# A change to a kernel

A Trainium2 kernel in Tile. Each change is traced through the code before it is run; then its result is given, and at the end why.

## The inputs

From the reference program:

~~~python
D_MODEL = 2048
BATCH = 1
SEQ = 256
DEPTH = 2
N_MIXERS = 2
NORM_EPS = 1e-6
SSD_EXPAND = 2
SSD_D_INNER = SSD_EXPAND * D_MODEL
SSD_HEAD_DIM = 64
SSD_N_HEADS = SSD_D_INNER // SSD_HEAD_DIM
SSD_N_GROUPS = 8
SSD_HEADS_PER_GROUP = SSD_N_HEADS // SSD_N_GROUPS
SSD_D_STATE = 128
SSD_CONV_WIDTH = 4
SSD_CHUNK = 128
SSD_CONV_DIM = SSD_D_INNER + 2 * SSD_N_GROUPS * SSD_D_STATE
SSD_IN_DIM = SSD_D_INNER + SSD_CONV_DIM + SSD_N_HEADS
DA_N_HEADS = 16
DA_HEAD_DIM = D_MODEL // DA_N_HEADS // 2
DA_V_DIM = 2 * DA_HEAD_DIM
Q_BLOCK = 128
D_FF = -(-8 * D_MODEL // (3 * 256)) * 256
kernel_name = "hybrid_ssd_diffattn_sandwich"
_drawn_inputs = setup_inputs
def setup_inputs(seed: int = 0) -> dict:
    key = jax.random.key(seed)
    ks = jax.random.split(key, 24)
    n_ssd = (DEPTH + 1) // 2
    n_att = DEPTH // 2
    f32 = jnp.float32
    def nrm(k, shape, scale):
        return jax.random.normal(k, shape, f32) * scale
    def gain(k, shape):
        return 1.0 + 0.02 * jax.random.normal(k, shape, f32)
    dt = jnp.exp(jax.random.uniform(ks[12], (n_ssd, SSD_N_HEADS), f32)
                 * (math.log(0.1) - math.log(0.001)) + math.log(0.001))
    return {
        "x": jax.random.normal(ks[0], (BATCH, SEQ, D_MODEL), f32),
        "norm_mix_pre": gain(ks[1], (DEPTH, D_MODEL)),
        "norm_mix_post": gain(ks[2], (DEPTH, D_MODEL)),
        "norm_ffn_pre": gain(ks[3], (DEPTH, D_MODEL)),
        "norm_ffn_post": gain(ks[4], (DEPTH, D_MODEL)),
        "ffn_w_gate": nrm(ks[5], (DEPTH, D_MODEL, D_FF), D_MODEL ** -0.5),
        "ffn_w_up": nrm(ks[6], (DEPTH, D_MODEL, D_FF), D_MODEL ** -0.5),
        "ffn_w_down": nrm(ks[7], (DEPTH, D_FF, D_MODEL), D_FF ** -0.5),
        "ssd_w_in": nrm(ks[8], (n_ssd, D_MODEL, SSD_IN_DIM), D_MODEL ** -0.5),
        "ssd_conv_w": nrm(ks[9], (n_ssd, SSD_CONV_WIDTH, SSD_CONV_DIM), SSD_CONV_WIDTH ** -0.5),
        "ssd_conv_b": nrm(ks[10], (n_ssd, SSD_CONV_DIM), 0.02),
        "ssd_dt_bias": dt + jnp.log(-jnp.expm1(-dt)),
        "ssd_a_log": jnp.log(jax.random.uniform(ks[11], (n_ssd, SSD_N_HEADS), f32, 1.0, 16.0)),
        "ssd_d": gain(ks[13], (n_ssd, SSD_N_HEADS)),
        "ssd_norm": gain(ks[14], (n_ssd, SSD_D_INNER)),
        "ssd_w_out": nrm(ks[15], (n_ssd, SSD_D_INNER, D_MODEL), SSD_D_INNER ** -0.5),
        "da_w_qkv": nrm(ks[16], (n_att, D_MODEL, 3 * D_MODEL), D_MODEL ** -0.5),
        "da_lambda_q1": nrm(ks[17], (n_att, DA_HEAD_DIM), 0.1),
        "da_lambda_k1": nrm(ks[18], (n_att, DA_HEAD_DIM), 0.1),
        "da_lambda_q2": nrm(ks[19], (n_att, DA_HEAD_DIM), 0.1),
        "da_lambda_k2": nrm(ks[20], (n_att, DA_HEAD_DIM), 0.1),
        "da_subln": gain(ks[21], (n_att, DA_V_DIM)),
        "da_w_out": nrm(ks[22], (n_att, D_MODEL, D_MODEL), D_MODEL ** -0.5),
    }
def setup_inputs(seed=0):
    import zlib
    import numpy as np
    out = dict(_drawn_inputs(seed))
    spreads = {}
    factors = {'norm_ffn_post': 3.293,
     'ssd_d': 10.078,
     'da_lambda_k1': 11.421,
     'da_lambda_q2': 4.13,
     'da_lambda_k2': 6.134,
     'da_subln': 40.672}
    for name, (base, spread) in spreads.items():
        noise = np.random.default_rng([zlib.crc32(name.encode()), seed]).standard_normal(out[name].shape)
        drawn = base * np.exp(spread * noise) if base else spread * noise
        out[name] = __import__('jax').numpy.asarray(drawn.astype(out[name].dtype))
    for name, factor in factors.items():
        out[name] = (out[name] * factor).astype(out[name].dtype)
    return out
~~~

## The kernel

This version passes the check below. Parts that the changes do not touch are left out, as marked.

~~~python
import math
from collections import deque
from contextlib import ExitStack
import concourse.bass as bass
import concourse.tile as tile
from concourse import mybir
from concourse._compat import with_exitstack
from concourse.masks import make_causal_mask, make_identity, make_upper_triangular
F32 = mybir.dt.float32
F32R = mybir.dt.float32r
AF = mybir.ActivationFunctionType
ALU = mybir.AluOpType
AX = mybir.AxisListType
P = 128
S = 256
NT = 2
D = 2048
KD = D // P
DI = 4096
NH = 64
FF = 5632
NFC = FF // 512
EPS = 1e-6
LAMBDA_INIT = 0.8 - 0.6 * math.exp(-0.3)
NEG = -1e30
WARM = 15
LAG = 4
LAG2 = 2
SEVEN = (2, 4, 6)
SEVEN_G = (2, 3, 4, 6)
SEVEN_F = (3, 2, 4, 6)
PARTS = [((10, 0, 1), (20, 0, 21, 1, 2, 3), {0: (21, 2), 2: (0, 21, 2)}),
# ... lines 33 to 35 left out
def trunk_kernel(ctx, tc, x_rows, x_cols, vec_cols, vec64, post_rows, lam_rows,
# ... lines 37 to 39 left out
    PSUM = bass.MemoryType.PSUM
    const = ctx.enter_context(tc.tile_pool(name="const", bufs=1))
    small = ctx.enter_context(tc.tile_pool(name="small", bufs=2))
    gapp = ctx.enter_context(tc.tile_pool(name="gapp", bufs=1))
    gap1 = gapp.tile([P, 8], F32, name="gap1")
    nc.gpsimd.memset(gap1, 0.0)
    mpool = ctx.enter_context(tc.tile_pool(name="mpool", bufs=2))
    actp = ctx.enter_context(tc.tile_pool(name="actp", bufs=8))
    rawp = ctx.enter_context(tc.tile_pool(name="rawp", bufs=3))
    ssd_ctx = ExitStack()
    hlA = ssd_ctx.enter_context(tc.tile_pool(name="hlA", bufs=4))
    accp = ctx.enter_context(tc.tile_pool(name="accp", bufs=4, space=PSUM))
    auxp = ctx.enter_context(tc.tile_pool(name="auxp", bufs=4, space=PSUM))
    dramp = ctx.enter_context(tc.tile_pool(name="dramp", bufs=1, space=bass.MemoryType.DRAM))
    def aux(name):
        return auxp.tile([P, 512], F32, tag="aux", name=name)
    ident = const.tile([P, P], F32, name="ident")
    make_identity(nc, ident)
    cols = const.tile([P, vec_cols.shape[1]], F32, name="cols")
    nc.scalar.dma_start(cols, vec_cols)
    o = 0
    def take(n):
        nonlocal o
        o += n
        return cols[:, o - n:o]
# ... lines 65 to 70 left out
    mhalf = const.tile([P, 1], F32, name="mhalf")
    nc.vector.memset(mhalf, -0.5)
    table = const.tile([P, 1], F32, name="table")
    nc.scalar.activation(table, mhalf, AF.Exp)
    def rstd_of(ss, n, name, eps=EPS):
        w = ss.shape[1]
        ms = small.tile([P, w], F32, tag=f"ms{w}", name=f"ms_{name}", bufs=4)
        nc.vector.tensor_scalar(ms, ss, 1.0 / n, eps, op0=ALU.mult, op1=ALU.add)
        r = small.tile([P, w], F32, tag=f"rs{w}", name=f"rs_{name}", bufs=6)
        e = mhalf if w == 1 else mhalf.to_broadcast([P, w])
        nc.gpsimd.tensor_tensor(r, ms, e, op=ALU.pow)
        return r
    gap0 = const.tile([P, 88], F32, name="gap0")
    nc.gpsimd.memset(gap0, 0.0)
    xT = [const.tile([P, 4, 2, S], F32R, name=f"xT{n}") for n in range(4)]
    xT_hi, xT_lo = [x[:, :, 0] for x in xT], [x[:, :, 1] for x in xT]
    def x_stat(kt, t):
        sl = slice(t * P, (t + 1) * P)
        return xT_hi[kt // 4][:, kt % 4, sl], xT_lo[kt // 4][:, kt % 4, sl]
# ... lines 90 to 93 left out
    def raw_tile():
        deep[1] += 1
        if deep[0] and deep[1] % 5 in (1, 3):
            return mpool.tile([P, 4, 512], F32, tag="m", name="rawm")
        return rawp.tile([P, 4, 512], F32, tag="raw", name="raw")
    def load(src):
        raw = rawp.tile([P, 4, 512], F32, tag="raw", name="raw")
        nc.sync.dma_start(raw, src)
        return raw
    def prep(raw, scale=None):
# ... lines 104 to 106 left out
        hi = hl[0].tile([P, w, 512], F32R, tag="hi", name=f"hi{i}")
        lo = hl[0].tile([P, w, 512], F32R, tag="lo", name=f"lo{i}")
# ... lines 109 to 117 left out
    def halves(src, scale=None, raw=None):
        raw = load(src) if raw is None else raw
        w = hl[1]
        for e in range(0, 4, w):
            hi, lo = prep(raw[:, e:e + w], scale and scale[e:e + w])
            for k in range(0, w, 2):
                yield hi[:, k:k + 2], lo[:, k:k + 2]
    deferred = []
    step_no = [0]
    def later(k, fn):
        at = step_no[0] + k
        i = len(deferred)
        while i and deferred[i - 1][0] > at:
            i -= 1
        deferred.insert(i, (at, fn))
    def tick():
        step_no[0] += 1
        while deferred and deferred[0][0] <= step_no[0]:
            deferred.pop(0)[1]()
    def lookup(dct, key):
        while key not in dct:
            deferred.pop(0)[1]()
        return dct[key]
    def flush(keep=0):
        while len(pending) > keep:
            pending.popleft()()
    def mv(blocks, stat, evac, lag, scale=None, loaded=(), cut=False):
        acc = {}
        last = 2 * len(blocks) - 1
        def run(i, t, hi, lo):
            if i == 0:
                acc[t] = accp.tile([P, 512], F32, tag="acc", name="acc")
# ... lines 150 to 152 left out
            for cs in (slice(0, 256), slice(256, 512)) if end else (slice(0, 512),):
                if end:
                    acc[t] = accp.tile([P, 512], F32, tag="acc", name="acc")
# ... lines 156 to 165 left out
        for b, src in enumerate(blocks):
            raw = loaded[b] if b < len(loaded) else None
            sc = scale(2 * b) + scale(2 * b + 1) if scale else None
            for i, (hi, lo) in enumerate(halves(src, sc, raw), 2 * b):
                run(i, 0, hi, lo)
                pending.append(lambda i=i, hi=hi, lo=lo: run(i, 1, hi, lo))
                flush(lag)
                tick()
    def mvs(jobs, order, stat, lag):
        acc = {}
        def run(job, i, t, hi, lo):
            blocks, evac = jobs[job]
            last = 2 * len(blocks) - 1
            if i == 0:
                acc[job, t] = accp.tile([P, 512], F32, tag="acc", name="acc")
            for j in range(2):
                xh, xl = stat(i, j, t)
                for q, (a, b) in enumerate(((xh, hi), (xh, lo), (xl, hi))):
                    nc.tensor.matmul(acc[job, t], a, b[:, j], start=(i == 0 and j == 0 and q == 0),
                                     stop=(i == last and j == 1 and q == 2))
            if i == last:
                evac(t, acc[job, t])
        for job, b in order:
            for i, (hi, lo) in enumerate(halves(jobs[job][0][b]), 2 * b):
                run(job, i, 0, hi, lo)
                pending.append(lambda job=job, i=i, hi=hi, lo=lo: run(job, i, 1, hi, lo))
                flush(lag)
                tick()
    def ws(blocks, evac):
        flush()
        acc = [accp.tile([P, 512], F32, tag="acc", name="acc") for _ in range(4)]
# ... lines 197 to 210 left out
    def pair(blocks, stat, seven, form, done):
# ... lines 212 to 214 left out
        def mm(k, st, hi, lo, last):
            first = k not in acc
            if first:
                acc[k] = (auxp.tile([P, 512], F32, tag="aux", name="cp") if isinstance(k, str) else
                          accp.tile([P, 512], F32, tag="acc", name="acc"))
            for q, (a, b) in enumerate(((st[0], hi), (st[0], lo), (st[1], hi))):
                nc.tensor.matmul(acc[k], a, b, start=first and q == 0, stop=last and q == 2)
        ss = {}
        for kp, src in enumerate(blocks):
# ... lines 224 to 226 left out
            if kp in seven:
                nc.gpsimd.dma_start(raw[:, 0:1], src[0][:, 1:2], accum_op=ALU.add)
            if kp not in seven:
                hi, lo = prep(raw)
                for t in range(NT):
                    for c, e in ((0, 2), (1, 0)):
                        for j in range(2):
                            mm((t, c), stat(kp, j, t), hi[:, e + j], lo[:, e + j], kp == end and j == 1)
                        if kp == end:
                            done(t, c, acc[(t, c)], ss)
                    tick()
                continue
            last = kp == seven[-1]
            hi, lo = prep(raw[:, 1:4])
            sh = hl[0].tile([P, 4, 512], F32R, tag="hi", name=f"sh{seq[0]}")
            sl = hl[0].tile([P, 4, 512], F32R, tag="lo", name=f"sl{seq[0]}")
            nc.vector.tensor_tensor(raw[:, 2], raw[:, 2], raw[:, 0], op=ALU.add)
            nc.scalar.copy(sh[:, 0], raw[:, 0])
            nc.scalar.copy(sh[:, 2], raw[:, 2])
            nc.vector.tensor_tensor(raw[:, 1], raw[:, 2], raw[:, 1], op=ALU.subtract)
            nc.scalar.copy(sh[:, 1], raw[:, 1])
            nc.vector.tensor_tensor(raw[:, 3], raw[:, 3], raw[:, 2], op=ALU.add)
            nc.scalar.copy(sh[:, 3], raw[:, 3])
            nc.vector.tensor_tensor(sl[:, 0:3], raw[:, 0:3], sh[:, 0:3].bitcast(F32), op=ALU.subtract)
            nc.vector.tensor_tensor(sl[:, 3], raw[:, 3], sh[:, 3].bitcast(F32), op=ALU.subtract)
            mm("p1", stat(kp, 0, 0), hi[:, 1], lo[:, 1], last)
            mm((0, 0), stat(kp, 1, 0), hi[:, 2], lo[:, 2], False)
            mm((0, 1), form(kp, 3), hi[:, 0], lo[:, 0], False)
            tick()
            mm("p6", form(kp, 2), sh[:, 2], sl[:, 2], last)
            mm("p5", form(kp, 1), sh[:, 1], sl[:, 1], last)
            mm("p7", form(kp, 0), sh[:, 0], sl[:, 0], last)
            mm((1, 0), stat(kp, 1, 1), sh[:, 3], sl[:, 3], False)
            tick()
            if last:
                s1, u, w, x = (t512(n) for n in ("s1", "su", "sw", "sx"))
                nc.scalar.copy(s1, acc["p1"])
                nc.vector.tensor_tensor(u, acc["p6"], s1, op=ALU.subtract)
                nc.vector.tensor_tensor(w, acc["p5"], u, op=ALU.add)
                nc.vector.tensor_tensor(u, acc["p7"], u, op=ALU.add)
                nc.vector.tensor_tensor(x, acc["p7"], w, op=ALU.add)
                ss.update({(0, 0): (s1, ALU.add), (0, 1): (w, ALU.add), (1, 0): (u, ALU.subtract), (1, 1): (x, ALU.add)})
    def split(dst_hi, dst_lo, src):
        nc.scalar.copy(dst_hi, src)
        nc.vector.tensor_tensor(dst_lo, src, dst_hi.bitcast(F32), op=ALU.subtract)
    def act_piece(src, name, scale=None):
        pt = aux(f"pt_{name}").rearrange("p (a b) -> p a b", a=4)
        for j in range(4):
            nc.tensor.transpose(pt[:, j], src[:, j * P:(j + 1) * P], ident)
        hi = actp.tile([P, 4, P], F32R, tag="acth", name=f"ah_{name}")
        lo = actp.tile([P, 4, P], F32R, tag="actl", name=f"al_{name}")
        if scale is None:
            split(hi, lo, pt)
        else:
            nc.scalar.activation(hi, pt, AF.Copy, scale=scale)
            nc.vector.scalar_tensor_tensor(lo, pt, scale, hi.bitcast(F32), op0=ALU.mult, op1=ALU.subtract)
        return hi, lo
    def row_sumsq(dst, src, junk):
        nc.scalar.activation(junk, src, AF.Square, accum_out=dst)
    def make_rstd_bc(dst, rs, diag):
        dgs = [diag() for _ in range(NT)]
        for t in range(NT):
            nc.gpsimd.tensor_scalar(dgs[t], ident, rs[t], None, op0=ALU.mult)
        def spread():
            pb = aux("pb")
            for t in range(NT):
                nc.tensor.matmul(pb[:, t * P:(t + 1) * P], ones, dgs[t], start=True, stop=True)
            nc.vector.tensor_copy(dst, pb[:, :S])
        return spread
    ones = const.tile([P, P], F32, name="ones")
    nc.gpsimd.memset(ones, 1.0)
    rstd_bc = const.tile([P, S], F32, name="rstd_bc")
    s4 = ssd_ctx.enter_context(tc.tile_pool(name="s4", bufs=5))
    s2 = ssd_ctx.enter_context(tc.tile_pool(name="s2", bufs=8))
    s1 = ssd_ctx.enter_context(tc.tile_pool(name="s1", bufs=2))
    pw_ = aux("pwarm")
    for _ in range(WARM):
        nc.tensor.matmul(pw_[:, :P], ones, ones, start=True, stop=True)
    z0_raw, xcs, xc_tiles = [], [], []
    for k2 in range(KD // 2):
        if k2 % 4 == 0:
            xc4 = mpool.tile([P, 4, 2, S], F32, tag="m", name="xc")
            xc_tiles.append(xc4)
        xcs.append(xc4[:, k2 % 4])
        nc.sync.dma_start(xcs[k2], x_cols[:, 2 * k2:2 * k2 + 2])
        if k2 < 6:
            if k2 % 2 == 0:
                z0_raw.append(rawp.tile([P, 4, 512], F32, tag="raw", name="raw"))
            ks = slice(k2 % 2 * 2, k2 % 2 * 2 + 2)
            nc.sync.dma_start(z0_raw[-1][:, ks], w_zxbc[0, k2 // 2][:, ks])
    x_made = set()
    def x_first(kt):
        if kt in x_made:
            return
        x_made.add(kt)
        xc = xcs[kt // 2][:, kt % 2]
        sc = pre_cols[0][:, kt:kt + 1]
        h = xT_hi[kt // 4][:, kt % 4]
        nc.scalar.activation(h, xc, AF.Copy, scale=sc)
        nc.vector.scalar_tensor_tensor(xT_lo[kt // 4][:, kt % 4], xc, sc, h.bitcast(F32),
                                       op0=ALU.mult, op1=ALU.subtract)
    def x_first_stat(i, j, t):
        x_first(2 * i + j)
        return x_stat(2 * i + j, t)
    dts = {}
    def dt_load():
        dts["raw"] = rawp.tile([P, KD, NH], F32, tag="raw", name="dtraw")
        nc.sync.dma_start(dts["raw"], w_dt)
    def dt_split():
        dts["hi"] = hlA.tile([P, KD, NH], F32R, tag="hi", name="dthi")
        dts["lo"] = hlA.tile([P, KD, NH], F32R, tag="lo", name="dtlo")
        split(dts["hi"], dts["lo"], dts["raw"])
    def dt_product():
        pdt = dts["p"] = accp.tile([P, 512], F32, tag="acc", name="pdt")
        for kt in range(KD):
            xh, xl = xT_hi[kt // 4][:, kt % 4], xT_lo[kt // 4][:, kt % 4]
            for q, (w, xx) in enumerate(((dts["hi"], xh), (dts["hi"], xl), (dts["lo"], xh))):
                nc.tensor.matmul(pdt[:NH, :S], w[:, kt], xx, start=(kt == 0 and q == 0),
                                 stop=(kt == KD - 1 and q == 2))
    rs0, rh0 = [], []
    def squares(e):
        q = xc_tiles[e].rearrange("p a e s -> p (a e s)")
        for k in (0, 1024):
            nc.scalar.activation(q[:, k:k + 1024], q[:, k:k + 1024], AF.Square)
        for w in (1024, 512):
            nc.vector.tensor_tensor(q[:, :w], q[:, :w], q[:, w:2 * w], op=ALU.add)
        return q
    def row_stats():
        for kt in range(KD):
            x_first(kt)
        qa, qb = sq[0], squares(1)
        nc.vector.tensor_tensor(qa[:, :512], qa[:, :512], qb[:, :512], op=ALU.add)
        nc.vector.tensor_tensor(qa[:, :S], qa[:, :S], qa[:, S:2 * S], op=ALU.add)
        pss = aux("pss")
        for t in range(NT):
            nc.tensor.matmul(pss[:, t:t + 1], qa[:, t * P:(t + 1) * P], ones[:, :1], start=True, stop=True)
        for t in range(NT):
            rs0.append(rstd_of(pss[:, t:t + 1], D, f"in{t}"))
            r = const.tile([P, 1], F32, name=f"rh0_{t}")
            nc.vector.tensor_scalar(r, rs0[t], 0.5, None, op0=ALU.mult)
            rh0.append(r)
    sq = []
    cwh = s1.tile([P, 48, 4], F32, tag="cwh", name="cwh", bufs=1)
    cbh = s1.tile([P, 48], F32, tag="cbh", name="cbh", bufs=1)
    def halve():
        nc.vector.tensor_scalar(cwh, conv_w, 0.5, None, op0=ALU.mult)
        nc.vector.tensor_scalar(cbh, conv_b, 0.5, None, op0=ALU.mult)
    tri = s1.tile([P, P], F32, tag="tri", name="tri", bufs=1)
    make_upper_triangular(nc, tri, 1.0, diag=True)
    v64 = s1.tile([NH, 2], F32, tag="v64", name="v64", bufs=1)
    nc.scalar.dma_start(v64, vec64)
    def ht(tag, name):
        return s1.tile([NH, S], F32, tag=tag, name=name, bufs=1)
    dt_tok = s1.tile([P, 2, NH], F32, tag="dt_tok", name="dt_tok", bufs=1)
    ac_tok = s1.tile([P, 2, NH], F32, tag="ac_tok", name="ac_tok", bufs=1)
    ex_tok = s1.tile([P, 2, NH], F32, tag="ex_tok", name="ex_tok", bufs=1)
    acum_d = dramp.tile([NH, S], F32, name="acum_d")
    dtr, ta, tb, tcx = ht("dtr", "dtr"), ht("ta", "ta"), ht("tb", "tb"), ht("tc", "tcx")
    def dt_chain():
        nc.vector.tensor_tensor(dtr, dts["p"][:NH, :S], rstd_bc[:NH], op=ALU.mult)
        nc.vector.tensor_scalar(dtr, dtr, v64[:, 0:1], None, op0=ALU.add)
        nc.vector.scalar_tensor_tensor(ta, dtr, -1.0, dtr, op0=ALU.mult, op1=ALU.max)
        nc.scalar.activation(ta, ta, AF.Exp, scale=-1.0)
        nc.vector.tensor_scalar(tb, ta, 2.0, None, op0=ALU.add)
        nc.vector.reciprocal(tb, tb)
        nc.vector.tensor_tensor(ta, ta, tb, op=ALU.mult)
        nc.vector.tensor_tensor(tb, ta, ta, op=ALU.mult)
        nc.vector.tensor_scalar(tcx, tb, 1.0 / 17, 1.0 / 15, op0=ALU.mult, op1=ALU.add)
        for k in (13, 11, 9, 7, 5, 3, 1):
            nc.vector.tensor_tensor(tcx, tcx, tb, op=ALU.mult)
            nc.vector.tensor_scalar(tcx, tcx, 1.0 / k, None, op0=ALU.add)
        nc.vector.tensor_tensor(tcx, tcx, ta, op=ALU.mult)
        nc.vector.tensor_scalar(dtr, dtr, 0.0, None, op0=ALU.max)
        nc.vector.scalar_tensor_tensor(dtr, tcx, 2.0, dtr, op0=ALU.mult, op1=ALU.add)
        aexp = s1.tile([NH, 1], F32, tag="aexp", name="aexp", bufs=1)
        nc.scalar.activation(aexp, v64[:, 1:2], AF.Exp)
        nc.vector.tensor_scalar(ta, dtr, aexp, -1.0, op0=ALU.mult, op1=ALU.mult)
        onesh = s1.tile([NH, P], F32, tag="onesh", name="onesh", bufs=1)
        nc.gpsimd.memset(onesh, 1.0)
        for c in range(2):
            cs = slice(c * P, (c + 1) * P)
            nc.vector.tensor_tensor_scan(tb[:, cs], onesh, ta[:, cs], 0.0, op0=ALU.mult, op1=ALU.add)
        nc.scalar.activation(tcx[:, :P], tb[:, :P], AF.Exp, scale=-1.0, bias=tb[:, P - 1:P])
        nc.scalar.activation(tcx[:, P:], tb[:, P:], AF.Exp)
        nc.sync.dma_start(acum_d, tb)
    def dt_token():
        pq = aux("pdt_tok")
        for k, (src, dst) in enumerate(((dtr, dt_tok), (tb, ac_tok), (tcx, ex_tok))):
            for c in range(2):
                sl = slice((k * 2 + c) * NH, (k * 2 + c + 1) * NH)
                nc.tensor.transpose(pq[:, sl], src[:, c * P:(c + 1) * P], ident[:NH, :NH])
        for k, dst in enumerate((dt_tok, ac_tok, ex_tok)):
            nc.vector.tensor_copy(dst, pq[:, k * 2 * NH:(k + 1) * 2 * NH].rearrange("p (c h) -> p c h", c=2))
    def conv_silu(ps, ch, dst):
        v = s1.tile([P, S], F32, tag="v", name="v", bufs=2)
        nc.scalar.activation(v, ps, AF.Identity, scale=cwh[:, ch, 3:4], bias=cbh[:, ch:ch + 1])
        for k in range(3):
            nc.vector.scalar_tensor_tensor(v[:, 3 - k:], ps[:, :S - 3 + k], cwh[:, ch, k:k + 1], v[:, 3 - k:],
                                           op0=ALU.mult, op1=ALU.add)
        th = s1.tile([P, S], F32, tag="th", name="th", bufs=2)
        nc.scalar.activation(th, v, AF.Tanh)
        nc.vector.scalar_tensor_tensor(dst, th, 1.0, v, op0=ALU.add, op1=ALU.mult)
    def conv_chunk(blocks, ch0, dst, then=None):
        xs, lows = {}, {}
        def conv():
            for ct in range(4):
                x = xs[ct]
                nc.vector.tensor_tensor(x, x, lows[ct], op=ALU.add)
                nc.vector.tensor_tensor(x, x, rstd_bc, op=ALU.mult)
                conv_silu(x, ch0 + ct, x)
        def evac(ct, ps, pl):
            if ct % 2 == 0:
                tk = s1.tile([P, 2, S], F32, tag="tk", name="tk")
                lows.update({ct + e: tk[:, e] for e in range(2)})
            xs[ct] = dst(ct)
            nc.scalar.copy(xs[ct], ps)
            nc.scalar.copy(lows[ct], pl)
            if ct == 3:
                later(1, conv)
                if then:
                    then()
        ws(blocks, evac)
    bT, cT = {}, {}
    def bc_chunk(which, half):
        def dst(ct):
            g = half * 4 + ct
            d = (bT, cT)[which][g] = s1.tile([P, S], F32, tag="bc", name="bc", bufs=8)
            return d
        conv_chunk([w_zxbc[16 + 2 * which + half, k] for k in range(4)], 32 + 8 * which + 4 * half, dst)
    ssd_act = {}
    def decay_load(g, c):
        mt = s4.tile([P, 8, P], F32, tag="s4", name="mt")
        nc.sync.dma_start(mt, acum_d[g * 8:g * 8 + 8, c * P:(c + 1) * P].partition_broadcast(P))
        return mt
    def decay(g, c, mt, cbm):
        for h in range(8):
            nc.scalar.activation(mt[:, h], mt[:, h], AF.Relu, scale=-1.0,
                                 bias=ac_tok[:, c, g * 8 + h:g * 8 + h + 1])
        nc.scalar.activation(mt, mt, AF.Exp, scale=-1.0)
        nc.vector.tensor_tensor(mt, mt, cbm[:, c].unsqueeze(1).to_broadcast([P, 8, P]), op=ALU.mult)
    def products_cb(g, st):
        pcb = aux("pcb")[:, :3 * P].rearrange("p (k q) -> p k q", k=3)
        nc.tensor.matmul(pcb[:, 0:2], bT[g][:, :P], cT[g], start=True, stop=True)
        nc.tensor.matmul(pcb[:, 2], bT[g][:, P:], cT[g][:, P:], start=True, stop=True)
        st["cbm"] = s1.tile([P, 2, P], F32, tag="cbm", name="cbm", bufs=1)
        nc.vector.tensor_tensor(st["cbm"], pcb[:, 0:3:2], tri.unsqueeze(1).to_broadcast([P, 2, P]), op=ALU.mult)
        st["cb"] = s1.tile([P, P], F32, tag="dg", name="cbx")
        nc.scalar.copy(st["cb"], pcb[:, 1])
    zs, ys, gated = {}, {}, {}
    def z_chunk(g, stat=lambda i, j, t: x_stat(2 * i + j, t), loaded=()):
        def z_evac(t, ps):
            z = zs[(t, g)] = s2.tile([P, 512], F32, tag="zs", name="zs", bufs=2)
            th = s2.tile([P, 512], F32, tag="t2", name="zth")
            nc.scalar.activation(th, ps, AF.Tanh, scale=rh0[t])
            nc.vector.scalar_tensor_tensor(z, th, 1.0, ps, op0=ALU.add, op1=ALU.mult)
            gate_group(g, t)
        mv([w_zxbc[g, k] for k in range(4)], stat, z_evac, 1, loaded=loaded)
    def x_chunk(g):
        st, mts = {}, {}
        def dst(ct):
            if ct == 0:
                st["x"] = s4.tile([P, 4, S], F32, tag="s4", name="xg")
            return st["x"][:, ct]
        later(4, lambda: mts.update({c: decay_load(g, c) for c in range(2)}))
        later(6, lambda: products_cb(g, st))
        for c in range(2):
            later(6 + c, lambda c=c: decay(g, c, mts[c], st["cbm"]))
        conv_chunk([w_zxbc[8 + g, k] for k in range(4)], g * 4, dst, lambda: scan_group(g, st, mts))
    def scan_group(g, st, mts):
        h8 = slice(g * 8, g * 8 + 8)
        xd = {}
        def tokens(c):
            xg = st["x"]
            px = aux("px")
            for j in range(4):
                nc.tensor.transpose(px[:, j * P:(j + 1) * P], xg[:, j, c * P:(c + 1) * P], ident)
            px3 = px.rearrange("p (h d) -> p h d", h=8)
            xdt = xd[c] = s2.tile([P, 8, 64], F32, tag="t2", name="xdt")
            nc.vector.tensor_tensor(xdt, px3, dt_tok[:, c, h8].unsqueeze(2).to_broadcast([P, 8, 64]), op=ALU.mult)
        def exb(c):
            return ex_tok[:, c, h8].unsqueeze(2).to_broadcast([P, 8, 64])
        def diag(c):
            py = st[("py", c)] = aux("py").rearrange("p (a l) -> p a l", a=4)
            for a in range(4):
                for e in range(2):
                    nc.tensor.matmul(py[e * 64:(e + 1) * 64, a], xd[c][:, 2 * a + e], mts[c][:, 2 * a + e],
                                     start=True, stop=True)
        def skip(c):
            xg, py = st["x"], st[("py", c)]
            yT = st[("yT", c)] = s2.tile([P, 4, P], F32, tag="t2", name="yT")
            for a in range(4):
                nc.vector.scalar_tensor_tensor(yT[:, a], xg[:, a, c * P:(c + 1) * P], dsk[:, g * 4 + a:g * 4 + a + 1],
                                               py[:, a], op0=ALU.mult, op1=ALU.add)
        def turn(c):
            pt = aux("pyt")
            for a in range(4):
                nc.tensor.transpose(pt[:, a * P:(a + 1) * P], st[("yT", c)][:, a], ident)
            y = s2.tile([P, 8, 64], F32, tag="t2", name="y")
            pt3 = pt.rearrange("p (h d) -> p h d", h=8)
            if c == 0:
                nc.scalar.copy(y, pt3)
            else:
                nc.vector.tensor_tensor(y, st["o"], pt3, op=ALU.add)
            ys[(c, g)] = y
            gate_group(g, c)
        def carry():
            nc.gpsimd.tensor_tensor(xd[0], xd[0], exb(0), op=ALU.mult)
        def off():
            pyo = aux("pyo")
            nc.tensor.matmul(pyo, st["cb"], xd[0].rearrange("p h d -> p (h d)"), start=True, stop=True)
            yo = st["o"] = s2.tile([P, 8, 64], F32, tag="t2", name="yo")
            nc.vector.tensor_tensor(yo, pyo.rearrange("p (h d) -> p h d", h=8), exb(1), op=ALU.mult)
        later(6, lambda: (tokens(0), tokens(1)))
        later(7, lambda: (diag(0), diag(1), skip(0), carry()))
        later(8, lambda: skip(1))
        later(10, lambda: (off(), turn(0), turn(1)))
    def gate_group(g, t):
        if (t, g) not in zs or (t, g) not in ys:
# ... lines 545 to 548 left out
        ss = small.tile([P, 1], F32, tag="ss1", name="ssg", bufs=3)
# ... lines 550 to 553 left out
        if t == NT - 1:
            later(5, lambda: ssd_act.update({(u, g): act_piece(gated[(u, g)], f"s{g}_{u}") for u in range(NT)}))
    m = {}
    def m_tile(t):
        mt = mpool.tile([P, 4, 512], F32, tag="m", name="m")
        for n in range(4):
            m[(t, n)] = mt[:, n]
        return mt
    xres, xr_of = {}, {}
    rstd = {}
    def norm_chain(t, ss4, last_mw, step, final, t512):
# ... lines 565 to 568 left out
            for cs in (slice(0, 256), slice(256, 512)) if final and n == 3 else (slice(0, 512),):
                nc.vector.scalar_tensor_tensor(xt[:, cs], mw[:, cs], rn, xt[:, cs], op0=ALU.mult, op1=ALU.add)
                if final:
                    (nc.scalar if n % 2 and not cs.start else nc.sync).dma_start(
                        out[t * P:(t + 1) * P, n * 512 + cs.start:n * 512 + cs.stop], xt[:, cs])
            if final:
                continue
            pt = aux("ptx")
            for j in range(4):
                nc.tensor.transpose(pt[:, j * P:(j + 1) * P], xt[:, j * P:(j + 1) * P], ident)
            for j in range(4):
                sl = slice(t * P, (t + 1) * P)
                sc = pre_cols[step + 1][:, 4 * n + j:4 * n + j + 1]
                pj = pt[:, j * P:(j + 1) * P]
                nc.scalar.activation(xT_hi[n][:, j, sl], pj, AF.Copy, scale=sc)
                nc.vector.scalar_tensor_tensor(xT_lo[n][:, j, sl], pj, sc, xT_hi[n][:, j, sl].bitcast(F32),
                                               op0=ALU.mult, op1=ALU.subtract)
        def stats():
            st = small.tile([P, 4], F32, tag="ss4", name="ss_x", bufs=3)
            for n in range(4):
                row_sumsq(st[:, n:n + 1], xres[(t, n)], t512("junk"))
            s1_ = small.tile([P, 1], F32, tag="ss1", name="ssx", bufs=3)
            nc.vector.tensor_reduce(s1_, st, axis=AX.X, op=ALU.add)
            rstd[(step, t)] = rstd_of(s1_, D, f"pre{step}_{t}")
        if not final:
            later(5, stats)
    def out_proj(w, first, last, acts, kgs, step, final, lag, t512, pw, scale=None, ns=range(4), two={}, forms=None, md=None, mid=None,
                 weave=False):
        def sums(t, n):
            mt = m[(t, n)]
            row_sumsq(ss4[t][:, n:n + 1], mt, t512("junk"))
            dst = t512("mw") if n == 3 else mt
            (nc.vector if n == 3 else nc.gpsimd).tensor_tensor(dst, mt, pw(n), op=ALU.mult)
            return dst
        up = sorted(kgs)
        def stat(kg, j, t):
            hi, lo = lookup(acts, (t, kg // 2))
            return hi[:, kg % 2 * 2 + j], lo[:, kg % 2 * 2 + j]
        def up_stat(i, j, t):
            return stat(up[i], j, t)
        def row(t, e):
            if t not in ss4:
                ss4[t] = small.tile([P, 4], F32, tag="ss4", name="ss_m", bufs=3)
            if e not in summed[t]:
                summed[t].add(e)
                return sums(t, e)
        ss4 = {}
        summed = {t: set() for t in range(NT)}
        if last:
            pw(0)
            if two:
                pw(1)
        for n, seven in two.items():
            def done(t, c, ps, ss, n=n):
                y, op = ss[(t, c)]
                k = (t, n + 1 - c)
                nc.vector.tensor_tensor(y, ps, y, op=op)
                dst = None if last else md[t][:, (n + 1 - c) * 512:(n + 2 - c) * 512]
                if last:
                    nc.vector.tensor_tensor(m[k], m[k], y, op=ALU.add)
                elif first:
                    nc.sync.dma_start(dst, y)
                else:
                    nc.gpsimd.dma_start(dst, y, accum_op=ALU.add)
            pair([[w[n + e, kg // 2][:, kg % 2 * 2:kg % 2 * 2 + 2] for e in range(2)] for kg in kgs],
                 lambda i, j, t: stat(kgs[i], j, t), [kgs.index(kg) for kg in seven], lambda i, f: form_of(lookup(forms, kgs[i]), f), done)
            if last:
                for e in (0, 1):
                    later(4 + e, lambda e=n + e: [row(t, e) for t in range(NT)])
        if mid:
            mid()
        woven = []
        for n in ns:
            if last:
                if n == 2 and 0 not in ns:
                    later(6, lambda: pw(2))
                else:
                    pw(n)
            def halfway(t, ps, cs):
                mt = m[(t, 3)]
                nc.vector.tensor_tensor(mt[:, cs], mt[:, cs], ps[:, cs], op=ALU.add)
                if cs.start == 0:
                    last_mw.append(t512("mw"))
                    sa = small.tile([P, 1], F32, tag="ss1", name="ssh", bufs=3)
                else:
                    sa = ss4[t][:, 3:4]
                row_sumsq(sa, mt[:, cs], t512("junk")[:, cs])
                if cs.start == 0:
                    nc.vector.scalar_tensor_tensor(ss4[t][:, 0:1], sa, 1.0 / D, ss4[t][:, 0:1], op0=ALU.mult, op1=ALU.add)
                nc.vector.tensor_tensor(last_mw[0][:, cs], mt[:, cs], pw(3)[:, cs], op=ALU.mult)
                if cs.start:
                    norm_chain(t, ss4[t], last_mw[0], step, final, t512)
            last_mw = []
            def evac(t, ps, cs=None, n=n):
                if cs is not None:
                    return halfway(t, ps, cs)
                if final and n == 3 and t == 1:
                    nc.vector.tensor_tensor(m[(t, n)], m[(t, n)], ps, op=ALU.add)
                    return
                if first:
                    if n == 0:
                        m_tile(t)
                    nc.scalar.copy(m[(t, n)], ps)
                else:
                    nc.vector.tensor_tensor(m[(t, n)], m[(t, n)], ps, op=ALU.add)
                if not last:
                    return
                for e in range(n):
                    row(t, e)
                dst = row(t, n)
                if n == 2:
                    p3 = small.tile([P, 1], F32, tag="ss1", name="p3", bufs=3)
                    nc.vector.tensor_reduce(p3, ss4[t][:, 0:3], axis=AX.X, op=ALU.add)
                    nc.vector.tensor_scalar(ss4[t][:, 0:1], p3, 1.0 / D, EPS, op0=ALU.mult, op1=ALU.add)
                if n == 3:
                    norm_chain(t, ss4[t], dst, step, final, t512)
            if weave and n < 2:
                woven.append(([w[n, kg // 2] for kg in up[::2]], evac))
                if n:
                    mvs(woven, [(0, 0), (0, 1), (0, 2), (1, 0), (1, 1), (1, 2), (0, 3), (1, 3)], up_stat, lag)
                continue
            mv([w[n, kg // 2] for kg in up[::2]], up_stat, evac, LAG if last and n == 3 else lag,
               (lambda i: [scale[:, 2 * up[i] + j:2 * up[i] + j + 1] for j in range(2)]) if scale is not None else None,
               cut=final and n == 3)
    for half in range(2):
        if half == 0:
            later(2, dt_load)
            later(5, dt_split)
            later(6, lambda: sq.append(squares(0)))
            later(7, halve)
            later(7, row_stats)
            later(8, dt_product)
            later(8, lambda: later(1, make_rstd_bc(rstd_bc, rs0, lambda: s1.tile([P, P], F32, tag="dg", name="dg"))))
            later(10, dt_chain)
            later(15, dt_token)
            z_chunk(0, x_first_stat, z0_raw)
        bc_chunk(0, half)
        bc_chunk(1, half)
        for g in range(half * 4, half * 4 + 4, 2):
            x_chunk(g)
            x_chunk(g + 1)
            if g > 0:
                z_chunk(g)
            z_chunk(g + 1)
        if half == 0:
            out_proj(w_so, True, False, ssd_act, list(range(8)), 0, False, 1, None, None, ssd_norm)
    out_proj(w_so, False, False, ssd_act, list(range(8, 16)), 0, False, 1, None, None, ssd_norm, ns=range(0, 1))
    flush()
    ssd_ctx.close()
    postp = ctx.enter_context(tc.tile_pool(name="postp", bufs=1))
    t5 = ctx.enter_context(tc.tile_pool(name="t5", bufs=8))
    hlB = ctx.enter_context(tc.tile_pool(name="hlB", bufs=4))
    def t512(name, shape=(P, 512)):
        return t5.tile(list(shape), F32, tag="t512", name=name)
    def load_post(ix):
        def get(n):
            if n not in w:
                w[n] = t512("wpost") if n % 2 else postp.tile([P, 512], F32, tag="post", name="wpost")
                nc.sync.dma_start(w[n], post_rows[ix, n * 512:(n + 1) * 512].partition_broadcast(P))
            return w[n]
        w = {}
        return get
    def xr_tile(name, shape=(P, 2, 512), dtype=F32):
        return postp.tile(list(shape), dtype, tag="xr", name=name, bufs=4)
    def make_form(dct, key, sums, t512, keep=None):
        xf = t512("xf", (P, 2, NT, P))
        f = t512("f", (P, 4, P))
        sums(key, xf)
        b = xf.rearrange("p j t q -> p (j t) q")
        nc.vector.tensor_tensor(f[:, 0:2], xf[:, 0, 1:2].to_broadcast([P, 2, P]), b[:, 0:4:3], op=ALU.subtract)
        nc.vector.tensor_tensor(f[:, 2], xf[:, 0, 0], f[:, 1], op=ALU.subtract)
        nc.vector.tensor_tensor(f[:, 3], xf[:, 1, 0], f[:, 2], op=ALU.subtract)
        ff = dct[key] = xr_tile("ff", (P, 4, 2, P), F32R)
        split(ff[:, :, 0], ff[:, :, 1], f)
        if keep:
            nc.sync.dma_start(keep, ff.rearrange("p f h q -> p (f h q)").bitcast(F32))
    def form_of(ff, f):
        return ff[:, f, 0], ff[:, f, 1]
    def fetch_x(src):
        for t in range(NT):
            for h in range(2):
                xt = xr_tile("x")
                nc.sync.dma_start(xt, src(t, h))
                xr_of[(t, h)] = xt
                for e in range(2):
                    xres[(t, 2 * h + e)] = xt[:, e]
    fetch_x(lambda t, h: x_rows[t, :, h * 1024:(h + 1) * 1024].rearrange("p (e k) -> p e k", e=2))
    hl[:] = [hlB, 4]
    out_proj(w_so, False, True, ssd_act, list(range(8, 16)), 0, False, LAG2, t512, load_post(0), ssd_norm, ns=range(1, 4))
    def u_stat(i, j, t):
        return x_stat(2 * i + j, t)
    xr_d = [[dramp.tile([P, 1024], F32, name=f"xr_d{t}{h}") for h in range(2)] for t in range(NT)]
    def ffn(wg, wu, wd, step, final):
        acts, gt, forms, keep, dforms = {}, {}, {}, {}, {}
        def rs(t):
            return lookup(rstd, (step - 1, t))
        def g_evac(t, ps):
            gt[(t, 10)] = t512("g")
            nc.scalar.activation(gt[(t, 10)], ps, AF.Silu, scale=rs(t))
        def u_evac(t, ps):
            g = gt[(t, 10)]
            nc.vector.scalar_tensor_tensor(g, ps, rs(t), g, op0=ALU.mult, op1=ALU.mult)
            acts[(t, 10)] = act_piece(g, f"f{step}_10_{t}")
        def kp_stat(kp, j, t):
            return x_stat(2 * kp + j, t)
        def kg_stat(kg, j, t):
            hi, lo = lookup(acts, (t, kg // 2))
            return hi[:, kg % 2 * 2 + j], lo[:, kg % 2 * 2 + j]
        def kp_sums(kp, xf):
            x = xT[kp // 2][:, kp % 2 * 2:kp % 2 * 2 + 2].bitcast(F32)
            nc.vector.tensor_tensor(xf.rearrange("p j t q -> p j (t q)"), x[:, :, 0], x[:, :, 1], op=ALU.add)
        def kg_sums(kg, xf):
            for t in range(NT):
                hi, lo = (a[:, kg % 2 * 2:kg % 2 * 2 + 2].bitcast(F32) for a in lookup(acts, (t, kg // 2)))
                nc.vector.tensor_tensor(xf[:, :, t], hi, lo, op=ALU.add)
        def form(kp, f):
            return form_of(lookup(forms, kp), f)
        def g_done(p):
            def done(t, c, ps, ss):
                g, op = ss[(t, c)]
                gt[(t, 2 * p + 1 - c)] = g
                nc.vector.tensor_tensor(g, ps, g, op=op)
                nc.scalar.activation(g, g, AF.Silu, scale=rs(t))
            return done
        def u_done(p):
            def done(t, c, ps, ss):
                ch = 2 * p + 1 - c
                g = gt[(t, ch)]
                y, op = ss[(t, c)]
                nc.vector.tensor_tensor(y, ps, y, op=op)
                nc.vector.scalar_tensor_tensor(g, y, rs(t), g, op0=ALU.mult, op1=ALU.mult)
                def piece():
                    acts[(t, ch)] = act_piece(g, f"f{step}_{ch}_{t}")
                later(3, piece)
            return done
        def twos(w, c):
            return [[w[c + e, kp // 2, :, kp % 2 * 2:kp % 2 * 2 + 2] for e in range(2)] for kp in range(8)]
        mv([wg[10, k] for k in range(4)], u_stat, g_evac, LAG)
        for t in range(NT):
            rs(t)
            for h in range(2):
                nc.sync.dma_start(xr_d[t][h].rearrange("p (e k) -> p e k", e=2), xr_of[(t, h)])
        for k, kp in enumerate(SEVEN_F):
            keep[kp] = dramp.tile([P, 8 * P], F32, name=f"form{step}_{kp}")
            later(1 + 3 * k, lambda kp=kp: make_form(forms, kp, kp_sums, t512, keep[kp]))
        mv([wu[10, k] for k in range(4)], u_stat, u_evac, LAG2)
        def form_later(k, kg):
            later(k, lambda: make_form(dforms, kg, kg_sums, t512))
        md = [dramp.tile([P, D], F32, name=f"md{step}_{t}") for t in range(NT)]
        deep[0] = True
        for pi, (part, kgs, two) in enumerate(PARTS):
            if pi:
                def reload(kp):
                    forms[kp] = xr_tile("ff", (P, 4, 2, P), F32R)
                    nc.gpsimd.dma_start(forms[kp].rearrange("p f h q -> p (f h q)"), keep[kp])
                forms.clear()
                for k, kp in zip((0, 0, 1, 5), SEVEN_F):
                    if k:
                        later(k, lambda kp=kp: reload(kp))
                    else:
                        reload(kp)
            for c in part:
# ... lines 831 to 845 left out
            else:
                deep[0] = False
                later(4, lambda: [nc.sync.dma_start(m_tile(t).rearrange("p n c -> p (n c)"), md[t])
                                  for t in range(NT)])
                out_proj(wd, False, True, acts, kgs, step, final, LAG2, t512, load_post(step), ns=range(2, 4),
                         two=two, forms=dforms,
                         mid=lambda: fetch_x(lambda t, h: xr_d[t][h].rearrange("p (e k) -> p e k", e=2)))
    ffn(w_g0, w_u0, w_d0, 1, False)
    causal = t512("causal", (P, P))
    make_causal_mask(nc, causal, NEG)
    lsum = const.tile([P, 2], F32, name="lsum")
    neglam = const.tile([P, 1], F32, name="neglam")
    def lam():
        lamv = t512("lamv", (P, 4, 64))
        nc.scalar.dma_start(lamv, lam_rows.partition_broadcast(P))
        for e in range(2):
            nc.vector.tensor_tensor(lamv[:, 2 * e], lamv[:, 2 * e], lamv[:, 2 * e + 1], op=ALU.mult)
            nc.vector.tensor_reduce(lsum[:, e:e + 1], lamv[:, 2 * e], axis=AX.X, op=ALU.add)
        nc.scalar.activation(lsum, lsum, AF.Exp)
        nc.vector.tensor_tensor(neglam, lsum[:, 1:2], lsum[:, 0:1], op=ALU.subtract)
        nc.vector.tensor_scalar(neglam, neglam, -LAMBDA_INIT, None, op0=ALU.add)
    later(14, lam)
    subc = const.tile([P, 1], F32, name="subc")
# ... lines 869 to 871 left out
    def attention_group(hg):
        v = {}
        def v_evac(t, ps):
            if t == 0:
                vt = mpool.tile([P, 4, 512], F32, tag="m", name="v")
                v.update({e: vt[:, e] for e in range(NT)})
            nc.scalar.activation(v[t], ps, AF.Copy, scale=lookup(rstd, (1, t)))
        mv([w_qkv[8 + hg, k] for k in range(4)], u_stat, v_evac, LAG2 if hg else LAG)
        flush()
        if hg == 0:
            make_rstd_bc(rstd_bc, [lookup(rstd, (1, t)) for t in range(NT)], lambda: t512("dg", (P, P)))()
            for t in range(NT):
                qsc.append(const.tile([P, 1], F32, name=f"qsc{t}"))
                nc.vector.tensor_scalar(qsc[t], rstd[(1, t)], 0.125, None, op0=ALU.mult)
        qk = {}
        def qk_evac(which, ct, ps, pl):
            if ct % 2 == 0:
                qk[(which, ct // 2)] = actp.tile([P, 2, S], F32, tag=("acth", "actl")[which], name="qk")
            dst = qk[(which, ct // 2)][:, ct % 2]
            nc.scalar.copy(dst, pl)
            nc.vector.tensor_tensor(dst, dst, ps, op=ALU.add)
            if which:
                nc.vector.tensor_tensor(dst, dst, rstd_bc, op=ALU.mult)
        for which in range(2):
            ws([w_qkv[4 * which + hg, k] for k in range(4)],
               lambda ct, ps, pl, which=which: qk_evac(which, ct, ps, pl))
        prT, es, eps_s = {}, {}, {}
        def scores(t, hps):
            nk, ts, nh = t + 1, slice(t * P, (t + 1) * P), 2 * len(hps)
            banks = [aux(f"sc{c}") if t else accp.tile([P, 512], F32, tag="acc", name=f"sc{c}") for c in range(2)]
            sc = [b[:, :nh * nk * P].rearrange("p (h k) -> p h k", h=nh) for b in banks]
            for h in range(nh):
                qT, kT = qk[(0, hps[h // 2])], qk[(1, hps[h // 2])]
                for c in range(2):
                    cp = slice(c * 64, (c + 1) * 64)
                    nc.tensor.matmul(sc[c][:, h], qT[cp, h % 2, ts], kT[cp, h % 2, :nk * P], start=True, stop=True)
            return t, hps, sc
        def softmax(t, hps, sc):
            nk, ts, nh = t + 1, slice(t * P, (t + 1) * P), 2 * len(hps)
            mx = small.tile([P, 2, 4], F32, tag="mx", name="mx", bufs=4)[:, :, :nh]
            sm = small.tile([P, 2, 4], F32, tag="sm", name="sm", bufs=4)[:, :, :nh]
# ... lines 913 to 922 left out
            rs = small.tile([P, 4], F32, tag="rsm", name="rsm", bufs=4)[:, :nh]
# ... lines 924 to 928 left out
            if t not in eps_s:
                eps_s[t] = small.tile([P, 4], F32, tag="eps", name="eps", bufs=4)
# ... lines 931 to 934 left out
        def turn(t, hps):
            nk, nh = t + 1, 2 * len(hps)
            pp = aux("pp").rearrange("p (h b q) -> p h b q", h=nh, b=nk)
            for h in range(nh):
                for kb in range(nk):
                    nc.tensor.transpose(pp[:, h, kb], es[(t, hps[h // 2])][:, h % 2, kb * P:(kb + 1) * P], ident)
            pr = t512("prT", (P, nh, nk, P))
            nc.scalar.copy(pr, pp)
            for k, hp in enumerate(hps):
                prT[(t, hp)] = pr[:, 2 * k:2 * k + 2]
        def weigh(t):
# ... lines 946 to 954 left out
            ss = small.tile([P, 4], F32, tag="sso", name="sso", bufs=2)
            nc.vector.tensor_reduce(ss, ob, axis=AX.X, op=ALU.add)
            nc.vector.scalar_tensor_tensor(ss, ss, 1.0 / P, eps_s[t], op0=ALU.mult, op1=ALU.add)
            ro = small.tile([P, 4], F32, tag="rs4", name="ro", bufs=6)
# ... lines 959 to 961 left out
        def piece(t):
            att[(t, hg)] = act_piece(es[t].rearrange("p h d -> p (h d)"), f"o{hg}_{t}", scale=subc)
        def all_scores():
            b = scores(1, (0,))
            a = scores(0, (0, 1))
            c = scores(1, (1,))
            for x in (a, b, c):
                softmax(*x)
        k = hg < 3
        later(2 + k, all_scores)
        later(9 + k, lambda: (turn(0, (0, 1)), turn(1, (0,)), turn(1, (1,))))
        later(10 + k, lambda: (weigh(0), weigh(1)))
        later(12 + k, lambda: (piece(0), piece(1)))
    for hg in range(4):
        attention_group(hg)
# ... lines 977 to 979 left out
def _pack(w):
    k, n = w.shape
    return w.reshape(k // 512, 4, P, n // 512, 512).transpose(3, 0, 2, 1, 4)
def _cols(v):
    v = v.reshape(v.shape[0] // P, P, -1).transpose(1, 0, 2)
    return v.reshape(P, -1)
# ... lines 986 to 1010 left out
def kernel(**inputs):
# ... lines 1012 to 1018 left out
    for name, v in _layout(_np, {k: _np.asarray(v) for k, v in inputs.items()}).items():
        v = _np.ascontiguousarray(v)
        arrays[f"in_{name}_dram"] = v
        args.append(nc.dram_tensor(f"in_{name}_dram", v.shape, _mybir.dt.from_np(v.dtype), kind="ExternalInput").ap())
    args.append(nc.dram_tensor("out_0_dram", (S, D), _mybir.dt.float32, kind="ExternalOutput").ap())
# ... lines 1024 to 1028 left out
~~~

## The check

Each version is built for the chip and then run in the instruction-level simulator with its race detector on. The run must end, and the outputs must be finite and agree with the reference within bounds. A version can fail by a data race, a semaphore race, a deadlock, NaN or inf, wrong values, a read of memory that it has not written, or a refusal by the build. The simulator fills memory that was never written with NaN and refuses most reads of bytes that still belong to an earlier tile. Tile gives a tile its slot at its first write; tiles of one tag take their slots in the order in which the code first writes them, while other ready work may be reordered; a deadlock over slots is found when the kernel is built. The race detector takes semaphore waits and drains, with what follows from them, as order. Queue order serves between TensorE's matmuls and transposes, except in the row-tile case below; on another engine it does not order a compute instruction's write after an earlier compute instruction's read, whatever the distance. It also counts as data races, when nothing orders them, two engines on one PSUM bank and 32-partition quadrant, reads included; two matmuls from different row tiles of one tiling mode into one bank and quadrant; and two Pool instructions in which different Q7 cores both read or both write the same 16 partitions, the cores being counted from each operand's start partition. A wait on an engine's compute instruction covers its earlier compute instructions. Most reads of SBUF or PSUM bytes last written under another tensor's name are refused, padding included.

## Change 1, to the kernel above

~~~diff
--- before.py
+++ after.py
@@ -354,6 +354,7 @@
     def row_stats():
         for kt in range(KD):
             x_first(kt)
+        dt_product()
         qa, qb = sq[0], squares(1)
         nc.vector.tensor_tensor(qa[:, :512], qa[:, :512], qb[:, :512], op=ALU.add)
         nc.vector.tensor_tensor(qa[:, :S], qa[:, :S], qa[:, S:2 * S], op=ALU.add)
@@ -697,7 +698,6 @@
             later(6, lambda: sq.append(squares(0)))
             later(7, halve)
             later(7, row_stats)
-            later(8, dt_product)
             later(8, lambda: later(1, make_rstd_bc(rstd_bc, rs0, lambda: s1.tile([P, P], F32, tag="dg", name="dg"))))
             later(10, dt_chain)
             later(15, dt_token)
~~~

### Trace

1. Hunk one: `row_stats` gains `dt_product()` after its sixteen `x_first(kt)` calls and before `squares(1)`. This touches one `accp` tile (tag "acc", [P,512] F32, one bank), reads `dts["hi"]`, `dts["lo"]` (hlA, tags "hi"/"lo") and all of `xT`. Hunk two: `later(8, dt_product)` goes away. No shape, pool or dtype changes.

2. Call times. `z_chunk(0, x_first_stat, z0_raw)` runs `mv` over 4 blocks, two i values each, so i = 0..7 and one `tick()` per i. Tick 2 runs `dt_load`, tick 5 `dt_split`, tick 6 `squares(0)`, tick 7 `halve` then `row_stats` (`later` inserts behind an equal step). `dt_product` moves from tick 8 (i=7) to tick 7 (i=6). Tick 8 still queues the `make_rstd_bc` closure for tick 9, and `dt_chain` stays at 10. The product is emitted exactly once.

3. Do the operands exist at tick 7? `dts["raw"]` is loaded at tick 2 and `split` writes `dthi` and `dtlo` at tick 5. By i=6 `x_first_stat` has made kt 0..13; the loop in `row_stats` makes 14 and 15 before the new call. First trip reads w[:,0] with xT_hi[0][:,0]; middle kt=8 reads xT_hi[2][:,0]; last kt=15 reads xT_hi[3][:,3]. Each has been written under its own name by `activation` and `scalar_tensor_tensor`. `dt_product` is defined above `row_stats`.

4. Does in-place squaring disturb anything? `squares(1)` overwrites `xc_tiles[1]`, while the product reads only `xT` and the dt pair. `x_first` for kt 8..15 still precedes that squaring in the code, so the tracked reads come first.

5. PSUM slots. `accp` has 4. Z's acc[0] and acc[1] are first written at i=0. `pdt` is now written while both are live: three of four. In the old order acc[0] had been evacuated in code at i=7, so peak occupancy is new, yet a free fourth slot remains. Could the order of first writes have changed? It is z0, z1, pdt, then the four tiles of `ws`, just as before, because z writes no new acc tile at i=7. The `cut` branch is for the final n=3 only, as its default is False here.

6. The following `ws` asks for four acc tiles with pdt not yet read by `dt_chain`. Is a cycle created by the move? pdt is read by `dtr = dts["p"] * rstd_bc`; `rstd_bc` needs `spread` at tick 9, whose matmuls take an `auxp` tile and not `accp`. Its inputs are `rs0` and diag tiles, from `pss`. Neither the release point of pdt nor the ws sequence moves, and the product finishes no later in emission. The ws loop is partly left out, but its relation to pdt's release is unaltered.

7. Does the pss chain now wait behind the product in a circle? The product needs xT, dthi and dtlo; none of these depends on `pss`, `rs0` or `rh0`. Z evacuation needs `rh0[t]`, appended at tick 7 before `run(7,0)`. The product requires no z evacuation, because pdt has its own free bank. Thus emitting 48 matmuls ahead of two `pss` matmuls costs delay only.

8. hlA slots, 4 per tag: dthi follows z's tiles up to i=4 and precedes i=5. Pending `run(6,1)` is emitted after the product now. It still holds z6's hi and lo, written before; the next hi for i=7 recycles an older tile or dthi. The last reader of dthi moves earlier, so no tile waits for a later-emitted reader that was earlier before. rawp first writes remain three z raws, dtraw, block 3's raw.

9. Interleaving of groups: product start is at kt=0,q=0 and stop at kt=15,q=2, in one closed run. The Trainium skill's PSUM page says `first_mm` clears one whole bank across the written quadrants; `pdt[:NH,:S]` has 64 partitions, quadrants 0 and 1 of its own bank. Z's open groups for t=1 are in other banks and keep their bits. K is 128 throughout, so no row tile differs. No other engine touches pdt's bank until its `dt_chain` read, which is a tracked dependency.

10. Values: same operands, same order of 48 additions. Neighbours on TensorE are `run(6,0)` before and `pss` after, in separate banks. Operand legality is unchanged, F32R from SBUF into F32 PSUM.

11. Weighing: the riskiest access is pdt's first write while both z accumulators are live; `bufs=4` on `accp` closes it, and the `x_first` loop above closes the reads of kt 14 and 15. No fault is found, and a pass is forecast.

Verdict before the run: it passes the check (chance of passing: 94 in 100).

### Result

The version passed the check. It also gave the right result on a Trainium2 chip.

## Why change 1 passed

A near version read memory that it had not written, or went out of bounds:

~~~text
RuntimeError: Attempt to read data for sbuf tensor xT3_102 (id: 15) accessed memory that's uninitialized
~~~

From that version to this one:

~~~diff
--- before.py
+++ after.py
@@ -355,4 +355,5 @@
         for kt in range(KD):
             x_first(kt)
+        dt_product()
         qa, qb = sq[0], squares(1)
         nc.vector.tensor_tensor(qa[:, :512], qa[:, :512], qb[:, :512], op=ALU.add)
@@ -697,5 +698,5 @@
             later(6, lambda: sq.append(squares(0)))
             later(7, halve)
-            later(7, lambda: (dt_product(), row_stats()))
+            later(7, row_stats)
             later(8, lambda: later(1, make_rstd_bc(rstd_bc, rs0, lambda: s1.tile([P, P], F32, tag="dg", name="dg"))))
             later(10, dt_chain)
~~~

`dt_product` reads all sixteen k-tiles of `xT`, but it now runs at tick 7. `z_chunk(0, x_first_stat, z0_raw)` ticks once per i, so tick 7 comes after `run(6, 0)`, when `x_first_stat` has made only kt 0 to 13. Tiles 14 and 15, positions 2 and 3 of `xT[3]`, are still unwritten. What writes them is the loop `for kt in range(KD): x_first(kt)` at the head of `row_stats`, and the added `dt_product()` stands behind it. The old `later(8, dt_product)` came after i=7 and after `row_stats`, so it was covered as well.

The near version used `later(7, lambda: (dt_product(), row_stats()))`. It has the same tick and the same matmuls, but the product is traced before the loop. Its message names `xT3_102` as uninitialized, the tensor holding kt 12 to 15, of which 14 and 15 are missing. The two versions differ only in that order.

The deciding rule comes from the code and the message: a read traced before its write has no producer to depend on. The other risk is the PSUM slot: two z accumulators are open and `pdt` takes a third of the four `accp` buffers. The dt operands were split at tick 5.

The trace in hindsight. Step 3 decided it: "By i=6 `x_first_stat` has made kt 0..13; the loop in `row_stats` makes 14 and 15 before the new call."

Step 10 is false in "Neighbours on TensorE are `run(6,0)` before": with lag 1, `flush(lag)` issues `run(5, 1)` after `run(6, 0)` and just before the tick. Step 9 is incomplete in "Z's open groups for t=1": t=0 is also open, since its last i is 7. Both groups have their own banks.

Step 8 rests on the unprinted width `hl[1]`, and step 6 on the partly left-out `ws` loop. The pass settles their slot doubts for the build and simulator, and the stated chip run shows a right result there.

To carry over. When a deferred consumer is moved to an earlier tick, count which tiles the lazy producer has written by then. Check on which side of the loop that completes them the call stands.
